# A change to a kernel

A Trainium2 kernel in raw Bass. Each change is traced through the code before it is run; then its result is given, and at the end why.

## The inputs

From the reference program:

~~~python
D_MODEL = 1024
BATCH = 1
SEQ = 512
DEPTH = 1
DEC_BATCH = 8
DEC_SEQ = 16
PAST_LEN = 512
CHUNK = 64
N_MEM = 256
EPS = 1e-6
GDN_HEADS = 4
GDN_DK = 128
GDN_DV = 128
GDN_CONV = 4
GDN_QK = GDN_HEADS * GDN_DK
GDN_V = GDN_HEADS * GDN_DV
GDN_CONV_DIM = 2 * GDN_QK + GDN_V
SC_DIM = 256
SC_GROUPS = 4
SC_CONV = 3
SB_HEADS = 4
SB_DH = 64
SB_W = SB_HEADS * SB_DH
SB_BLOCK = 128
D_MIX = GDN_V + SC_DIM + SB_W
IN_SIZES = (GDN_QK, GDN_QK, GDN_V, GDN_V, GDN_HEADS, GDN_HEADS,
            SC_DIM, SC_DIM, SC_DIM, SB_W, SB_W, SB_W)
D_IN = 2 * GDN_QK + 2 * GDN_V + 2 * GDN_HEADS + 3 * SC_DIM + 3 * SB_W
MEM_HEADS = 4
MEM_DH = 128
MEM_W = MEM_HEADS * MEM_DH
D_FF = 2816
FFN_CONV = 3
kernel_name = "hybrid_streaming_encoder_step"
F32 = jnp.float32
~~~

The reference program's inputs, by name, type and shape:

~~~text
x_prompt: float32 [1, 512, 1024]
x_sample: float32 [8, 16, 1024]
mem_prompt: float32 [1, 256, 1024]
state_gdn: float32 [1, 8, 4, 128, 128]
cache_gdn_conv: float32 [1, 8, 3, 1536]
cache_sc_conv: float32 [1, 8, 2, 256]
cache_sb_k: float32 [1, 8, 512, 4, 64]
cache_sb_v: float32 [1, 8, 512, 4, 64]
cache_mem_k: float32 [1, 8, 256, 4, 128]
cache_mem_v: float32 [1, 8, 256, 4, 128]
cache_ffn_conv: float32 [1, 8, 2, 2816]
norm_mix_g: float32 [1, 1024]
w_in: float32 [1, 1024, 3592]
gdn_conv_w: float32 [1, 4, 1536]
gdn_A_log: float32 [1, 4]
gdn_dt_bias: float32 [1, 4]
gdn_norm_g: float32 [1, 128]
sc_conv_w: float32 [1, 3, 256]
sc_norm_g: float32 [1, 256]
sb_norm_g: float32 [1, 256]
w_mix_out: float32 [1, 1024, 1024]
norm_mem_g: float32 [1, 1024]
mem_in_norm_g: float32 [1, 1024]
w_mq: float32 [1, 1024, 512]
w_mk: float32 [1, 1024, 512]
w_mv: float32 [1, 1024, 512]
mq_norm_g: float32 [1, 128]
mk_norm_g: float32 [1, 128]
w_mo: float32 [1, 512, 1024]
norm_ffn_g: float32 [1, 1024]
w_gate: float32 [1, 1024, 2816]
w_up: float32 [1, 1024, 2816]
ffn_conv_w: float32 [1, 3, 2816]
w_down: float32 [1, 2816, 1024]
~~~

## The kernel

This version passes the check below. Parts that the changes do not touch are left out, as marked.

~~~python
import concourse.bass as bass
from concourse import mybir
from contextlib import ExitStack
import math
F32 = mybir.dt.float32
F32R = mybir.dt.float32r
ALU = mybir.AluOpType
ACT = mybir.ActivationFunctionType
AX = mybir.AxisListType
P = 128
D_MODEL, SEQ, DEC_BATCH, DEC_SEQ, PAST_LEN = 1024, 512, 8, 16, 512
KD = D_MODEL // P
TOK = SEQ + DEC_BATCH * DEC_SEQ
PT = SEQ // P
NT = TOK // P
HALF = TOK // 2
N_MEM, EPS = 256, 1e-6
HEADS, DK = 4, 128
GDN_DIM = 3 * HEADS * DK
SC_DIM, SB_W, SB_DH = 256, 256, 64
# ... lines 21 to 29 left out
BLK = 2048
LEVELS = 7
# ... lines 32 to 43 left out
EARLY = 1152
ARENA = 16512
R0 = ARENA
R1 = R0 + NT * D_MODEL * 4
R2 = R1 + 2 * KD * TOK * 4
RF = R2 + 5 * BLK * 4
R3 = R2 + 6 * BLK * 4
CQ = R3 + 16 * TOK * 4
KT = CQ + 2 * TOK * 4
YB = KT + 2 * TOK * 4
TILE = 2048
# ... lines 55 to 61 left out
def hybrid_step(nc, A, O):
    ctx = ExitStack()
    with ctx:
        at_r5 = [R5]
        def at(name, shape, offset, dt=F32):
            return nc.alloc_sbuf_tensor_at(name, shape, dt, offset=offset)
        def keep(name, shape, dt=F32):
            n = 4
            for s in shape[1:]:
                n *= s
            t = at(name, shape, at_r5[0], dt)
            at_r5[0] += (n + 31) // 32 * 32
            return t
        def sem(name):
            return ctx.enter_context(nc.semaphore(name))
        def spread(ap, axis, shape):
            return ap.unsqueeze(axis).to_broadcast(shape)
        xres = at("xres", [P, NT, D_MODEL], R0)
        mhi = at("mhi", [P, KD, N_MEM], EARLY, F32R)
        memT = at("memT", [P, KD, N_MEM], RF)
        mlo = at("mlo", [P, KD, N_MEM], RF, F32R)
        scr = [at(f"scr{n}", [P, HEADS, P], R0 + 2048 * n) for n in range(10)]
        att_a = [at(f"att_a{n}", [P, 640], R0 + 5152 * n) for n in range(DEEP)]
        att_m = [at(f"att_m{n}", [P, 648], R0 + 5152 * n + 2560 if n < 3 else MEMV) for n in range(DEEP)]
# ... lines 86 to 89 left out
        SLOT = (EARLY, EARLY + 4096, EARLY + 8192, MEMV - 4096, RF, RF + 4096,
# ... lines 91 to 95 left out
        XT = [at(f"XT{n}", [P, HEADS, P], EARLY + TILE * n) for n in range(NT)]
        qkD = [at(f"qkD{n}", [P, HEADS, P], EARLY + TILE * (NT + n) if n < 2 else RF + TILE * (n - 2)) for n in range(NT)]
        LT = [at(f"LT{n}", [P, HEADS, P], R5 + TILE * n) for n in range(NT)]
        BT = TILE // 2
        XTb = [at(f"XTb{n}", [P, HEADS, BLOCK], R0 + TILE * (1, 1, 3, 3, 5)[n] + BT * (n % 2)) for n in range(NT)]
        Xb = [at(f"Xb{n}", [P, HEADS, BLOCK], MEMV - 4096 + BT * n if n < PT else R0 + TILE * 5 + BT) for n in range(NT)]
        lmb = [at(f"lmb{n}", [P, HEADS, BLOCK], MEMV + BT * n if n < PT else CQ + BT * (n - PT)) for n in range(LM_RING)]
        stS = at("stS", [P, DEC_BATCH, HEADS, P], R1 + 20480)
        stP = [at(f"stP{n}", [P, HEADS, P], R1 + 20480 + 16384 + 2048 * n) for n in range(2)]
        mkraw = [at(f"mkraw{n}", [P, 2, 512], R1 + 12288 + 4096 * n if n < 7 else EARLY) for n in range(DEC_BATCH)]
        kmT = [at(f"kmT{n}", [P, HEADS, N_MEM], EARLY + 4096 * n if n < 3 else R5 + 3328 + 4096 * (n - 3) if n < 5
                  else R1 + 4096 * (n - 5)) for n in range(DEC_BATCH)]
# ... lines 108 to 114 stand in the diff
        mxlo = at("mxlo", [P, KD, TOK], R1, F32R)
        sqA = [at(f"sqA{n}", [P, TOK], EARLY + 2560 * n if n < 4 else RF + 2560 * (n - 4) if n < 7 else SLOT[3]) for n in range(8)]
        sumrow = at("sumrow", [P, TOK], EARLY + 4 * 2560)
        qdiag = [at(f"qdiag{n}", [P, HEADS, P], EARLY + TILE * n) for n in range(2)]
# ... lines 119 to 126 left out
        cq = at("cq", [P, 2, TOK], CQ)
        cq_odd = [at(f"cq_odd{n}", [P, SEQ], o) for n, o in enumerate((R0 + 18016, R3 + 38912))]
# ... lines 129 to 132 left out
        xhi = at("xhi", [P, KD, TOK], R0, F32R)
        xlo = at("xlo", [P, KD, TOK], R3 + KD * TOK * 4, F32R)
        SQX = (0, 1, 2, 1)
        mrow = [at(f"mrow{n}", [P, D_MODEL], CQ + 4096 * n) for n in range(2)]
# ... lines 137 to 150 left out
        pz = [at(f"pz{n}", [P, HEADS, 2, P], RF + 2 * TILE * n) for n in range(2)]
        act = at("act", [P, FT, TOK], R3)
        half_block = KD // 2
        S_HI = [EARLY + 5120 * n for n in range(3)] + [R0 + 14848]
# ... lines 155 to 157 left out
        v1, v2, v3 = [at(f"v{n + 1}", [P, HALF], (RF + 3 * TILE, R0 + 12288, R0 + 13568)[n]) for n in range(3)]
        lead_hi, lead_lo = [at(f"lead_{n}", [P, LEAD, TOK], R0 + LEAD * TOK * 4 * i, F32R) for i, n in enumerate(("hi", "lo"))]
        first_hi, first_lo = [at(f"first_{n}", [P, FIRST, TOK], EARLY + FIRST * TOK * 4 * i, F32R) for i, n in enumerate(("hi", "lo"))]
        ckv = keep("ckv", [P, NT, 512])
        yc = keep("yc", [P, 2, TOK])
        scC = at("scC", [P, 2, TOK], at_r5[0] - 2 * TOK * 4)
        w8pad = at("w8pad", [P, KD, 32], MEMV)
        memkT = keep("memkT", [P, HEADS, N_MEM])
        assert at_r5[0] == MEMV
        memv = keep("memv", [P, 2, 512])
        at_cb = at_r5[0]
        cb = [keep(f"cb{n}", [P, 672]) for n in range(2)]
        LTb = [at(f"LTb{n}", [P, HEADS, BLOCK], at_cb + BT * n) for n in range(NT)]
        smp_v, smp_kb, smp_kd = [at(f"smp_{n}", [P, HEADS, P], o) for n, o in
                                 (("v", at_cb), ("kb", at_cb + 2688), ("kd", RF + 3 * TILE))]
        xn3 = [at(f"xn3{n}", [P, D_MODEL], at_r5[0] - 2 * 2688 - 4096 * (2 - n)) for n in range(2)]
# ... lines 174 to 185 stand in the diff
        thi = {n: at(f"thi_{n}", [P, 3, half_block, P], o[1], F32R) for n, o in T_AT.items()}
        S_LO.append(at_r5[0])
        slo = [at(f"slo{n}", [P, half_block, HALF], o, F32R) for n, o in enumerate(S_LO)]
        sraw = [at(f"sraw{n}", [P, half_block, HALF], o) for n, o in enumerate(S_LO)]
        xq = {(0, 0): at("xq11", [P, half_block, HALF], RF), (0, 1): at("xq12", [P, half_block, HALF], at_ones),
              (1, 0): at("xq21", [P, half_block, HALF], R3 + 51200), (1, 1): at("xq22", [P, half_block, HALF], R3 + 46080)}
        bident = keep("bident", [P, BLOCK])
        newm = keep("newm", [P, 224])
        newi = keep("newi", [P, 224])
        own8 = keep("own8", [P, DEC_BATCH])
        add4 = keep("add4", [P, 8])
        lanes = keep("lanes", [P, LANES])
        epsc = keep("epsc", [P, 1])
        nA = keep("nA", [P, HEADS])
# ... lines 200 to 206 left out
        stat = keep("stat", [P, 3, 40])
        gains = keep("gains", [P, 2, KD])
        mstat = keep("mstat", [P, 4, NT, HEADS])
        qscale = keep("qscale", [P, 2, NT, HEADS])
        gba = keep("gba", [P, NT, 8])
        beta = keep("beta", [P, NT, HEADS])
        gdec = keep("gdec", [P, NT, HEADS])
        gtmp = keep("gtmp", [P, 4, NT, HEADS])
        gcs = keep("gcs", [P, NT, 4, HEADS])
# ... lines 216 to 221 stand in the diff
        etot = keep("etot", [P, NT, HEADS])
        etotS = keep("etotS", [P, HEADS, DEC_BATCH])
        cst = keep("cst", [P, 12, 27])
        scst = keep("scst", [P, 2, 18])
# ... lines 226 to 229 left out
        assert at_r5[0] <= 229344, at_r5[0]
        bank = [ctx.enter_context(nc.psum_tensor(f"bank{b}", [P, 512], F32)) for b in range(8)]
        bank_full = [sem(f"bank_full{b}") for b in range(8)]
        bank_free = [sem(f"bank_free{b}") for b in range(8)]
        w_loaded = [sem(f"w_loaded{n}") for n in range(3)]
        s = {n: sem(n) for n in (
# ... lines 236 to 242 stand in the diff
            "max_ready", "prob_ready", "om_hi", "qz_ready", "ffn_conv", "ffn_silu", "ahi_ready",
            "alo_ready", "out_sb", "out_mk", "out_mv", "out_rows", "out_frows", "out_pstate", "out_sstate",
            "quarters", "s_raw", "s_hi", "s_lo", *[f"t{n}_{k}" for n in ("raw", "hi", "lo") for k in ("gate", "up")],
            "rows_kept", "rows_back", "tap_ready", "out_y", "dve_chain", "act_chain", "pool_chain")}
        def flat(t):
            return t[:, :, :].rearrange("p a b -> p (a b)")
# ... lines 249 to 259 left out
        def last_level(i):
            return LEVELS - 2 if i < PT else SAMPLE_LEVELS - 1
# ... lines 262 to 265 left out
        def tri(i):
            return uptri if i < PT else up16
# ... lines 268 to 278 left out
        def filled(eng, key):
            b, n = use[key]
            eng.wait_ge(bank_full[b], n)
            return b
        def evacuated(eng, key):
            b, n = use[key]
# ... lines 285 to 287 left out
        def items_at(e):
            return [n if 0 <= n < NI else None for n in (e, e - 2, e - 3, e - 4)]
# ... lines 290 to 294 left out
        def passed(eng, key):
            kind, what = ends[key]
            if kind == "bank":
                filled(eng, what)
            else:
                eng.wait_ge(s["kstep"], what)
# ... lines 301 to 336 left out
        NI = 20
# ... lines 338 to 340 left out
        GN = (4, 5, 6, 7, 0, 1, 2, 3)
# ... lines 342 to 357 left out
        def _(pe):
# ... lines 359 to 368 left out
            def done(ins, key):
                ins.then_inc(bank_full[use[key][0]], 1)
# ... lines 371 to 432 left out
            def down(name, half, blks, left, tiles, ready=None, behind=lambda i: None, cut=lo_cut):
# ... lines 434 to 437 left out
                for i in blks:
                    cut(pe, i)
                    wh, wl = wv(whi, i), wv(wlo, i)
                    for kk in range(blocks[i][1]):
                        if ready:
                            ready(half, k)
                        hi, lo = left(half, k)
# ... lines 445 to 458 left out
            def rows_tiles(name, half, blks, left, ts):
# ... lines 460 to 462 left out
                for i in blks:
# ... lines 464 to 466 left out
                    for b, t in zip(bs, ts):
                        tt = slice(t * P, (t + 1) * P)
                        for kk in range(blocks[i][1]):
                            hi, lo = left(half, k + kk)
# ... lines 471 to 513 left out
            def turn_probs(n):
# ... lines 515 to 517 left out
                lo = 640 - nb * P
# ... lines 519 to 576 left out
            def ready_x(h, k):
# ... lines 578 to 589 left out
                if k == 7:
# ... lines 591 to 593 left out
                    for t in range(NT):
                        ins = T.transpose(bank[b][:, 8 * t:8 * t + 8], rx[0:8, t * P:(t + 1) * P], ident[0:8, 0:8])
# ... lines 596 to 603 left out
            for h in range(2):
                b = take(("gates", h))
# ... lines 606 to 610 left out
                done(ins, ("gates", h))
            def turn_gates():
                evacuated(pe, ("gates", 0))
                evacuated(pe, ("gates", 1))
                pe.wait_ge(s["add4_ready"], 1)
                b = take(("gates", 2))
                for t in range(NT):
                    ins = T.matmul(bank[b][:, 8 * t:8 * t + 8], gT[:, t * P:(t + 1) * P], add4[:, :], start=True, stop=True)
                done(ins, ("gates", 2))
            def turn_keys():
                for t in range(NT):
                    evacuated(pe, ("ck", 0, t))
                for hp in range(2):
                    for g, ts in enumerate(((0, 1, 2, 3), (4,))):
                        b = take(("kT", hp, g))
                        for j, t in enumerate(ts):
                            ins = T.transpose(bank[b][:, j * P:(j + 1) * P], ckv[:, t, hp * P:(hp + 1) * P], ident[:, :])
# ... lines 628 to 639 left out
            def norm_columns():
# ... lines 641 to 643 left out
                for t in range(NT):
                    ins = T.matmul(bank[b][:, 8 * t:8 * t + 8], sumrow[:, t * P:(t + 1) * P],
                                   ident[:, :].rearrange("p (g r) -> p g r", r=32)[:, :, 0:2], start=True, stop=True)
                done(ins, ("norms", 0))
            ring[0] = "woven"
            for u, (name, i, c, h) in enumerate(UNITS):
# ... lines 650 to 667 left out
                    turn_values(back)
                if valued is not None:
                    values(valued)
# ... lines 671 to 676 stand in the diff
                if i == PT:
                    T.matmul(bank[b][:, 8:8 + HEADS * DEC_BATCH], ones[:, :], flat(gown), start=True, stop=True)
                done(T.matmul(bank[b][:, 4:8], (ones if i < PT else same16)[:, :], gdec[:, i, :],
# ... lines 680 to 686 stand in the diff
                    b = take((name, i))
                    for h in range(HEADS):
                        ins = T.matmul(bank[b][:, h * P:(h + 1) * P], qkvz[:, 4 + h, tt], qkvz[:, f0 + h, tt],
                                       start=True, stop=True)
                    done(ins, (name, i))
# ... lines 692 to 698 stand in the diff
            decay_rows(0)
            for i in range(NT):
                if i > 0:
# ... lines 702 to 735 left out
            def turn_vk(i):
                tt = slice(i * P, (i + 1) * P)
                for name, f0 in (("Vt", 8), ("Kt", 4)):
                    b = take((name, i))
                    for h in range(HEADS):
                        ins = T.transpose(bank[b][:, h * P:(h + 1) * P], qkvz[:, f0 + h, tt], ident[:, :])
# ... lines 742 to 749 left out
            for i in range(PT):
                evacuated(pe, ("dX", LEVELS - 2, i))
                b = take(("X", LEVELS - 2, i))
                for h in range(HEADS):
                    ins = T.transpose(packed(b)[upper, h, :], XT[i][upper, h, upper], ident[upper, upper])
                done(ins, ("X", LEVELS - 2, i))
            turn_vk(0)
            for i in range(PT):
                evacuated(pe, ("X", LEVELS - 2, i))
                b = take(("Y", LEVELS - 1, i))
                for h in range(HEADS):
                    ins = T.matmul(packed(b)[lower, h, :], LT[i][upper, h, lower], Xb[i][upper, h, :], start=True, stop=True)
                done(ins, ("Y", LEVELS - 1, i))
            for i in range(PT):
                evacuated(pe, ("Y", LEVELS - 1, i))
                b = take(("dX", LEVELS - 1, i))
                for h in range(HEADS):
                    ins = T.matmul(packed(b)[upper, h, :], Xb[i][lower, h, :], XT[i][lower, h, lower], start=True, stop=True)
                done(ins, ("dX", LEVELS - 1, i))
            def w_part(i):
                evacuated(pe, ("dX", (LEVELS if i < PT else SAMPLE_LEVELS) - 1, i))
# ... lines 771 to 1087 left out
        def _(sp):
# ... lines 1089 to 1202 left out
            for i in range(B_DN[0][0] + 2, NB):
                load_w(i)
                if i == B_DN[0][0] + 2:
                    passed(sp, ("dn", 0, LEAD - 1))
# ... lines 1207 to 1218 left out
        def _(pool):
# ... lines 1220 to 1228 left out
            G.memset(ones[:, :], 1.0).then_inc(s["ones_ready"], 1)
            link(G.memset(ident[:, :], 0.0))
            sel(out=ident[:, :], in_=ident[:, :], compare_op=ALU.not_equal, fill=1.0, base=0, pattern=[[-1, P]],
                channel_multiplier=1).then_inc(s["ident_ready"], 1)
            def cut_lo(i):
                pool.wait_ge(s["w_hi_ready"], i + 1)
                G.tensor_tensor(wv(wlo, i), wv(wraw, i), wv(whi, i).bitcast(F32), ALU.subtract)\
# ... lines 1236 to 1238 left out
            link(G.tensor_tensor(add4[:, :], ident[:, 0:8], ident[:, 32:40], ALU.add))
            link(G.tensor_tensor(add4[:, :], add4[:, :], ident[:, 64:72], ALU.add))
            G.tensor_tensor(add4[:, :], add4[:, :], ident[:, 96:104], ALU.add).then_inc(s["add4_ready"], 1)
# ... lines 1242 to 1256 left out
            sel(out=uptri[:, :], in_=ones[:, :], compare_op=ALU.is_ge, fill=0.0, base=0, pattern=[[1, P]],
# ... lines 1258 to 1266 left out
            link(sel(out=s64, in_=s64, compare_op=ALU.is_ge, fill=0.0, base=0, pattern=[[-64, 2], [0, 64]],
                     channel_multiplier=1))
            link(sel(out=s64, in_=s64, compare_op=ALU.is_ge, fill=0.0, base=63, pattern=[[64, 2], [0, 64]],
# ... lines 1270 to 1275 stand in the diff
            for l in range(1, LEVELS):
                m = 1 << l
# ... lines 1278 to 1283 left out
            for l in range(LEVELS):
                up = lmask[:, l + 1, :] if l < LEVELS - 1 else uptri[:, :]
                link(G.tensor_tensor(lmask[:, l, :], up, lmask[:, l, :], ALU.subtract))
            link(G.tensor_copy(lmask[lower, 0:LEVELS - 1, upper], lmask[lower, 0:LEVELS - 1, lower]))
            link(G.tensor_copy(bident[upper, :], ident[upper, upper]))
            link(G.tensor_copy(bident[lower, :], ident[lower, lower]))
            link(G.tensor_tensor(newi[:, 0:P], same16[:, :], up16[:, :], ALU.subtract))
            for q in range(1, 8):
                link(G.tensor_tensor(newi[:, 0:16], newi[:, 0:16], newi[:, 16 * q:16 * q + 16], ALU.add))
            link(G.tensor_copy(newm[0:64, 96:112], newi[0:64, 0:16]))
            link(G.tensor_copy(newm[64:P, 112:128], newi[64:P, 0:16]))
            G.tensor_scalar(newi[:, :], newm[:, :], -1.0, 1.0, ALU.mult, ALU.add).then_inc(s["consts"], 1)
            past = [n for n in range(NI) if not is_sample(n)]
# ... lines 1297 to 1302 left out
            def decays(i):
                pool.wait_ge(s["dt_ready"], i + 1)
                if i >= 2:
                    pool.wait_ge(s["lt_ready"], i - 1)
                G.tensor_tensor(scr[8 + i % 2][:, :, :], scr[4 + i % 2][:, :, :],
                                spread(tri(i)[:, :], 1, [P, HEADS, P]), ALU.mult).then_inc(s["dtu_ready"], 1)
            def level_mask(n):
                l, i = LM_ORDER[n]
                if n >= LM_RING:
                    filled(pool, ("Y",) + LM_ORDER[n - LM_RING])
                G.tensor_tensor(lmb[n % LM_RING][:, :, :], LTb[i][:, :, :], spread(lmask[:, l, upper], 1, [P, HEADS, BLOCK]),
                                ALU.mult).then_inc(s["lm_ready"], 1)
# ... lines 1315 to 1324 stand in the diff
            for i in range(NT):
                if i + 1 < NT:
                    decays(i + 1)
                pool.wait_ge(s["lb_ready"], i + 1)
                link(G.tensor_tensor(XTb[i][:, :, :], LTb[i][:, :, :], spread(lmask[:, 0, upper], 1, [P, HEADS, BLOCK]), ALU.mult))
                G.tensor_tensor(XTb[i][:, :, :], spread(bident[:, :], 1, [P, HEADS, BLOCK]), XTb[i][:, :, :], ALU.subtract)\
# ... lines 1331 to 1341 left out
            passed(pool, B_SB)
# ... lines 1343 to 1347 left out
            for h in range(HEADS):
                if h >= 2:
                    filled(pool, ("dSs", h - 2, 1))
                G.tensor_tensor(vmask[h % 2][:, :, :], spread(smp_vn[:, h, :], 1, [P, DEC_BATCH, P]),
                                spread(own8[:, :], 2, [P, DEC_BATCH, P]), ALU.mult).then_inc(s["vm_ready"], 1)
            for n, f in enumerate(GN):
# ... lines 1354 to 1356 left out
                G.tensor_tensor(mxlo[:, f, :], mixed(f), mxhi[:, f, :].bitcast(F32), ALU.subtract)\
                    .then_inc(s["ylo_ready"], 1)
            passed(pool, B_MV[1])
# ... lines 1360 to 1365 left out
            for k in range(2):
                G.tensor_tensor(xq[0, k][:, :, :], quarter(hhi, 0, k).bitcast(F32), quarter(hlo, 0, k).bitcast(F32), ALU.add)\
                    .then_inc(s["quarters"], 1)
            def weight_sums(kind, j):
                i, t = gu_block(kind, j), traw[kind]
                pool.wait_ge(w_loaded[i % 3], 16 * (i // 3 + 1))
                passed(pool, gu_block(kind, j - 1))
                w = wv(wraw, i)
                G.tensor_tensor(t[:, 0], corner(w, 0, 1), corner(w, 0, 0), ALU.subtract)
                G.tensor_tensor(corner(w, 0, 1), corner(w, 1, 1), corner(w, 0, 1), ALU.subtract).then_inc(s["traw_" + kind], 1)
                pool.wait_ge(s["traw_" + kind], 2 * seventh(kind, j) - 1)
                link(G.tensor_tensor(t[:, 1], corner(w, 1, 1), t[:, 0], ALU.subtract))
                G.tensor_tensor(t[:, 2], corner(w, 1, 0), t[:, 1], ALU.subtract).then_inc(s["traw_" + kind], 1)
# ... lines 1379 to 1383 left out
        def _(act_e):
# ... lines 1385 to 1391 left out
            def cut_hi(i):
# ... lines 1393 to 1395 left out
                elif i >= 2:
                    passed(e, i - 2)
# ... lines 1398 to 1404 left out
            def rstd(col, n=1, width=D_MODEL, sem="rstd_ready"):
                link(V(stat[:, 1, col:col + n], stat[:, 0, col:col + n], ACT.Ln, bias=epsc[:, :], scale=1.0 / width))
                V(stat[:, 2, col:col + n], stat[:, 1, col:col + n], ACT.Exp, scale=-0.5).then_inc(s[sem], 1)
# ... lines 1408 to 1415 left out
            def token_hi(p):
                e.wait_ge(s[f"x_loaded{p}"], 16)
                for k in (2 * p, 2 * p + 1):
                    V(xhi[:, k, :], xT[:, k, :], ACT.Copy, scale=gains[:, 0, k:k + 1]).then_inc(s["xhi_ready"], 1)
# ... lines 1420 to 1440 left out
            V(rx[:, :], rx[:, :], ACT.Exp, scale=-0.5).then_inc(s["rx_ready"], 1)
# ... lines 1442 to 1447 left out
            for t in range(NT):
                b = filled(e, ("ck", 0, t))
                V(ckv[:, t, :], bank[b][:, :], ACT.Copy, scale=rcol[:, t:t + 1]).then_inc(bank_free[b], 1)
# ... lines 1451 to 1476 left out
            scale = SB_DH ** -0.5
            def sb_in(n):
# ... lines 1479 to 1486 left out
                for g, (c0, c1) in enumerate(((640 - w, 640),) if kind == "p" else ((0, 512), (512, 640))):
# ... lines 1488 to 1490 left out
                    V(att_m[n % DEEP][:, c0:c1], z, ACT.Sigmoid, scale=-scale).then_inc(bank_free[b], 1)
# ... lines 1492 to 1497 left out
            def to_sbuf_half(dst, key, h):
                b = filled(e, key)
# ... lines 1500 to 1533 left out
            def values_out(n):
                x = SB_ITEMS[n][1]
                if x >= 2:
                    passed(e, ("av", n - 2))
                b = filled(e, ("ov", n))
                V(ovs[x % 2][:, :], bank[b][:, 0:P], ACT.Copy).then_inc(bank_free[b], 1)
            for u, (name, i, c, h) in enumerate(UNITS):
                if c == 0 and h == 0:
                    cut_hi(i + 1)
                key, ct = (name, c, h), (u - 8) // 2
# ... lines 1544 to 1548 left out
                if name == "sC":
                    to_sbuf_half(scC[:, c, :], key, h)
                elif name != "sx":
# ... lines 1552 to 1555 left out
                    conv_half(ct, key, h)
# ... lines 1557 to 1575 left out
            e.preload_act_table_set(LN_EXP)
            def decay_source(i):
# ... lines 1578 to 1587 stand in the diff
            link(V(gtmp[:, 1], gtmp[:, 3], ACT.Abs))
            link(V(gtmp[:, 1], gtmp[:, 1], ACT.Exp, scale=-1.0))
            V(gtmp[:, 1], gtmp[:, 1], ACT.Ln, bias=ones[:, 0:1])
            V(nA[:, :], alog[:, :], ACT.Exp).then_inc(s["gates_act"], 1)
            b = filled(e, ("norms", 0))
            V(lnr[:, :, :, :].rearrange("p t h e -> p (t h e)"), bank[b][:, 0:8 * NT], ACT.Ln, bias=epsc[:, :]).then_inc(bank_free[b], 1)
            z_out(1)
            e.wait_ge(s["gates"], 1)
            filled(e, ("z", NI - 1, 0))
# ... lines 1597 to 1603 stand in the diff
                for g in range(2):
                    ins = V(LTb[i][half64(g), :, :], LT[i][half64(g), :, half64(g)], ACT.Copy)
                ins.then_inc(s["lb_ready"], 1)
            for i in range(NT):
# ... lines 1608 to 1614 left out
                ins.then_inc(s["small_exp"], 1)
                e.wait_ge(s["dif_ready"], i + 1)
                V(scr[4 + i % 2][:, :, :], scr[4 + i % 2][:, :, :], ACT.Exp).then_inc(s["dt_ready"], 1)
                if i >= 2:
                    e.wait_ge(s["lt_ready"], i - 1)
                b = filled(e, ("grow", i))
                V(scr[6 + i % 2][:, :, :], quad(b), ACT.Exp).then_inc(bank_free[b], 1)
                if i + 2 < NT:
                    decay_source(i + 2)
# ... lines 1624 to 1629 stand in the diff
            blocks_out(PT)
            for l, i in LM_ORDER:
                b = filled(e, ("Y", l, i))
# ... lines 1633 to 1640 left out
            for i in range(PT):
                b = filled(e, ("X", LEVELS - 2, i))
                V(Xb[i][upper, :, :], packed(b)[upper, :, :], ACT.Copy).then_inc(bank_free[b], 1)
            for i in range(PT):
                b = filled(e, ("Y", LEVELS - 1, i))
                V(Xb[i][lower, :, :], packed(b)[lower, :, :], ACT.Copy, scale=-1.0).then_inc(bank_free[b], 1)
# ... lines 1647 to 1650 left out
            def w_part(i):
                b = filled(e, ("wT", i))
                if i < PT:
                    ins = V(scr[6 + i % 2][:, :, :], quad(b), ACT.Copy, scale=-1.0)
                else:
                    for n in range(2):
                        ins = V(apart(apart_w[:, n, :, :], n), apart(quad(b), n), ACT.Copy, scale=-1.0)
# ... lines 1658 to 1664 left out
            def group_rms(n):
                if n >= 2:
                    e.wait_ge(s["y_ready"], n - 1)
                for h in range(2):
                    b = filled(e, ("gn", n, h))
                    V(rG[n % 2][:, h * HALF:(h + 1) * HALF], bank[b][:, 0:HALF], ACT.Ln, bias=epsc[:, :],
                      scale=1.0 / (DK if GN[n] < 4 else SB_DH)).then_inc(bank_free[b], 1)
                evacuated(e, ("gn", n, 1))
                V(rG[n % 2][:, :], rG[n % 2][:, :], ACT.Exp, scale=-0.5).then_inc(s["rf_ready"], 1)
# ... lines 1674 to 1749 left out
            V(qscale[:, 1], qscale[:, 0], ACT.Exp, scale=-0.5).then_inc(s["qroot_ready"], 1)
# ... lines 1751 to 1817 left out
            def first_tap(ct):
# ... lines 1819 to 1825 left out
                V(out[:, SEQ:TOK].rearrange("p (b t) -> p b t", b=DEC_BATCH), conv_s(t)[:, :, first:first + DEC_SEQ],
                  ACT.Copy, scale=w).then_inc(s["tap_ready"], 1)
# ... lines 1828 to 1881 left out
        def _(dve):
# ... lines 1883 to 1908 left out
            def hidden_lo(k):
                dve.wait_ge(s["hhi_ready"], k + 1)
                V.tensor_tensor(hlo[:, k, :], xT[:, k, :], hhi[:, k, :].bitcast(F32), ALU.subtract).then_inc(s["hlo_ready"], 1)
            def token_lo(k):
                dve.wait_ge(s["xhi_ready"], k + 1)
                V.scalar_tensor_tensor(out=xlo[:, k, :], in0=xT[:, k, :], scalar=gains[:, 0, k:k + 1],
                                       in1=xhi[:, k, :].bitcast(F32), op0=ALU.mult, op1=ALU.subtract).then_inc(s["xlo_ready"], 1)
# ... lines 1916 to 1968 left out
            def conv(t, out, w, taps, state, npads, taken=None):
# ... lines 1970 to 1978 left out
                for k in range(1 if taken else 0, taps):
# ... lines 1980 to 1983 left out
                    else:
                        V.scalar_tensor_tensor(out=out[:, 0:SEQ], in0=a, scalar=w[:, k:k + 1], in1=out[:, 0:SEQ],
                                               op0=ALU.mult, op1=ALU.add)
                        ins = V.scalar_tensor_tensor(out=os, in0=bb, scalar=w[:, k:k + 1], in1=os,
                                                     op0=ALU.mult, op1=ALU.add)
# ... lines 1989 to 2026 left out
            def weights(n):
# ... lines 2028 to 2042 left out
                link(V.tensor_tensor_scan(mr, mr, ones[:, 0:1].to_broadcast([P, w]), 1.0, ALU.mult, ALU.mult))
                V.tensor_tensor(a[:, 640 - w:640], a[:, 640 - w:640], m[:, 641 - w:641], ALU.mult)\
                    .then_inc(s["A_ready"], 1)
            def beta_decay():
                dve.wait_ge(s["gates_act"], 2)
                link(V.tensor_scalar(gtmp[:, 0], gtmp[:, 0], 1.0, None, ALU.add))
                V.reciprocal(beta[:, :, :], gtmp[:, 0])
                link(V.tensor_scalar(gtmp[:, 2], gtmp[:, 3], 0.0, None, ALU.max))
                link(V.tensor_tensor(gtmp[:, 2], gtmp[:, 2], gtmp[:, 1], ALU.add))
                link(V.scalar_tensor_tensor(out=gdec[:, :, :], in0=gtmp[:, 2], scalar=-1.0,
                                            in1=spread(nA[:, :], 1, [P, NT, HEADS]), op0=ALU.mult, op1=ALU.mult))
                V.tensor_tensor(gown[:, :, :], spread(gdec[:, PT, :], 2, [P, HEADS, DEC_BATCH]),
                                spread(own8[:, :], 1, [P, HEADS, DEC_BATCH]), ALU.mult).then_inc(s["gates"], 1)
            def log_norms():
                evacuated(dve, ("norms", 0))
                link(V.tensor_tensor(ratio[:, :, :], lnr[:, :, :, 1], lnr[:, :, :, 0], ALU.subtract))
                V.tensor_scalar(lnr[:, :, :, 0], lnr[:, :, :, 0], -0.5, -0.5 * math.log(DK), ALU.mult, ALU.add)
# ... lines 2060 to 2066 stand in the diff
                    cut_lo(i + 1)
                if u == 1:
                    b = filled(dve, ("gates", 2))
                    V.tensor_copy(flat(gba), bank[b][:, 0:8 * NT]).then_inc(bank_free[b], 1)
                    evacuated(dve, ("gates", 2))
                    V.tensor_tensor(gtmp[:, 3], gba[:, :, 4:8], spread(dtb[:, :], 1, [P, NT, HEADS]), ALU.add)\
                        .then_inc(s["gates_act"], 1)
# ... lines 2074 to 2077 left out
                if u in EVENT_AT and EVENT_AT[u] < NI:
# ... lines 2079 to 2083 left out
            beta_decay()
            log_norms()
# ... lines 2086 to 2093 stand in the diff
                b = filled(dve, ("gcol", i))
                link(V.tensor_tensor(gcs[:, i, 0, :], bank[b][:, 0:4], lnr[:, i, :, 1], ALU.subtract))
                V.tensor_tensor(gcs[:, i, 3, :], bank[b][:, 0:4], lnr[:, i, :, 1], ALU.add)
                V.tensor_tensor(gcs[:, i, 2, :], bank[b][:, 4:8], gcs[:, i, 0, :], ALU.subtract)
                if i < PT:
                    ins = V.tensor_copy(gcs[:, i, 1, :], bank[b][:, 4:8])
                else:
                    ins = V.tensor_copy(flat(etotS), bank[b][:, 8:8 + HEADS * DEC_BATCH])
                ins.then_inc(bank_free[b], 1)
                b = filled(dve, ("grow", i))
                if i >= 2:
                    dve.wait_ge(s["dtu_ready"], i - 1)
                for h in range(HEADS):
                    ins = V.tensor_scalar(scr[4 + i % 2][:, h, :], bank[b][:, h * P:(h + 1) * P], gcs[:, i, 0, h:h + 1], RMAX,
                                          ALU.subtract, ALU.min)
                ins.then_inc(s["dif_ready"], 1)
            def turn_blocks(i, first=True):
                if first:
                    dve.wait_ge(s["xt0_ready"], i + 1)
                V.transpose(flat(Xb[i]), flat(XTb[i])).then_inc(s["xb_ready"], 1)
# ... lines 2114 to 2119 stand in the diff
                V.tensor_tensor(bege[:, i, :], bege[:, i, :], beta[:, i, :], ALU.mult)
                dve.wait_ge(s["dtu_ready"], i + 1)
                d = scr[8 + i % 2][:, :, :]
# ... lines 2123 to 2129 left out
                b = filled(dve, ("brow", i))
                V.tensor_tensor(LT[i][:, :, :], LT[i][:, :, :], quad(b), ALU.mult).then_inc(bank_free[b], 1)
                evacuated(dve, ("grow", i))
# ... lines 2133 to 2138 left out
            def vk_part(i):
# ... lines 2140 to 2143 left out
                V.tensor_tensor(slots[0][:, :, :], quad(b), spread(beta[:, i, :], 2, [P, HEADS, P]), ALU.mult)\
                    .then_inc(bank_free[b], 1)
                b = filled(dve, ("Kt", i))
                V.tensor_tensor(slots[1][:, :, :], quad(b), spread(bege[:, i, :], 2, [P, HEADS, P]), ALU.mult)\
                    .then_inc(s["kd_ready"], 1)
                V.tensor_tensor(slots[2][:, :, :], quad(b), spread(kdec[:, i, :], 2, [P, HEADS, P]), ALU.mult)\
                    .then_inc(bank_free[b], 1)
            gate_yb(0, 0)
            for n, (l, i) in enumerate(LM_ORDER):
# ... lines 2153 to 2159 left out
                if l < last_level(i):
                    V.tensor_tensor(XTb[i][:, :, :], XTb[i][:, :, :], packed(b), ALU.subtract).then_inc(bank_free[b], 1)
# ... lines 2162 to 2165 left out
                for g in range(2):
                    ins = V.tensor_tensor(XT[i][half64(g), :, half64(g)], XTb[i][half64(g), :, :], packed(b)[half64(g), :, :],
                                          ALU.subtract)
# ... lines 2169 to 2172 left out
            for i in range(PT):
                b = filled(dve, ("dX", LEVELS - 1, i))
# ... lines 2175 to 2188 left out
            def sample_state(h):
                for g in range(2):
                    b = filled(dve, ("dSs", h, g))
                    for j in range(4):
                        bt = 4 * g + j
                        ins = V.scalar_tensor_tensor(out=stS[:, bt, h, :], in0=stS[:, bt, h, :], scalar=etotS[:, h, bt:bt + 1],
                                                     in1=bank[b][:, j * P:(j + 1) * P], op0=ALU.mult, op1=ALU.add)
# ... lines 2196 to 2233 left out
            def add_res(name, half, t):
                b = filled(dve, (name, half, t))
                c = slice(512 * half, 512 * half + 512)
                V.tensor_tensor(xres[:, t, c], xres[:, t, c], bank[b][:, :], ALU.add).then_inc(bank_free[b], 1)
# ... lines 2238 to 2299 left out
            def om_part(i):
# ... lines 2301 to 2303 left out
                V.tensor_tensor(omlo[:, :, c], quad(b), omhi[:, :, c].bitcast(F32), ALU.subtract).then_inc(bank_free[b], 1)
# ... lines 2305 to 2360 left out
            def act_lo(n):
                half, k = divmod(n, FT)
                dve.wait_ge(s["ahi_ready"], n + 1)
                hi, lo = act_slots(n)
                V.tensor_tensor(lo, act[:, k, :], hi.bitcast(F32), ALU.subtract).then_inc(s["alo_ready"], 1)
            def token_sums():
# ... lines 2367 to 2379 left out
                V.tensor_tensor(raw[3], x(0, 1), raw[1], ALU.subtract).then_inc(s["s_raw"], 4)
# ... lines 2381 to 2385 left out
            def weight_sums(kind, j):
# ... lines 2387 to 2393 left out
                V.tensor_tensor(corner(w, 0, 1), corner(w, 1, 1), corner(w, 0, 1), ALU.subtract).then_inc(s["traw_" + kind], 1)
                dve.wait_ge(s["traw_" + kind], 2 * seventh(kind, j) - 1)
                link(V.tensor_tensor(t[:, 1], corner(w, 1, 1), t[:, 0], ALU.subtract))
                V.tensor_tensor(t[:, 2], corner(w, 1, 0), t[:, 1], ALU.subtract).then_inc(s["traw_" + kind], 1)
# ... lines 2398 to 2562 left out
~~~

## The check

Each version is built for the chip and then run in the instruction-level simulator with its race detector on. The run must end, and the outputs must be finite and agree with the reference within bounds. A version can fail by a data race, a semaphore race, a deadlock, NaN or inf, wrong values, a read of memory that it has not written, or a refusal by the build. The simulator fills memory that was never written with NaN and refuses most reads of bytes that still belong to an earlier tile.

## Change 1, to the kernel above

~~~diff
--- before.py
+++ after.py
@@ -108,7 +108,10 @@
         vmask = [at(f"vmask{n}", [P, DEC_BATCH, P], R5 + 4096 * n) for n in range(2)]
         apart_q, apart_w = [at("apart_q", [P, 2, HEADS, P], R1), at("apart_w", [P, 2, HEADS, P], R1 + 2 * TILE)]
         smp_vn, smp_o = [at(f"smp{n}", [P, HEADS, P], R1 + TILE * (4 + n)) for n in range(2)]
-        rsrc = [[at(f"rsrc{n}{m}", [P, HEADS, P], CQ + TILE * (2 * n + m)) for m in range(2)] for n in range(2)]
+        rhi = [[at(f"rhi{n}{m}", [P, HEADS, P], CQ + TILE * (2 * n + m), F32R) for m in range(2)] for n in range(2)]
+        RLO = ((CQ + 4 * TILE, R0), (RF + 3 * TILE, R0 + 2 * TILE))
+        rlo = [[at(f"rlo{n}{m}", [P, HEADS, P], RLO[n][m], F32R) for m in range(2)] for n in range(2)]
+        rraw = [at(f"rraw{n}", [P, HEADS, P], RLO[n][0]) for n in range(2)]
         sqG = [at(f"sqG{n}", [P, TOK], CQ + TOK * 4 * n) for n in range(2)]
         rG = [at(f"rG{n}", [P, TOK], KT + TOK * 4 * n) for n in range(2)]
         mxhi = at("mxhi", [P, KD, TOK], R3 + 4 * TOK * 4, F32R)
@@ -174,12 +177,13 @@
         junk3 = at("junk3", [P, D_MODEL], at_r5[0] - 2 * 2688)
         ident = keep("ident", [P, P])
         ones = keep("ones", [P, P])
+        ones_r = keep("ones_r", [P, P], F32R)
         uptri = keep("uptri", [P, P])
         up16 = keep("up16", [P, P])
         same16 = keep("same16", [P, P])
         same64 = keep("same64", [P, P])
         lmask = keep("lmask", [P, LEVELS, P])
-        at_ones = at_r5[0] - (5 + LEVELS) * P * 4
+        at_ones = at_r5[0] - (6 + LEVELS) * P * 4
         T_AT = {"gate": (R0, R0 + 6144), "up": (RF, at_ones)}
         traw = {n: at(f"traw_{n}", [P, 3, half_block, P], o[0]) for n, o in T_AT.items()}
         tlo = {n: at(f"tlo_{n}", [P, 3, half_block, P], o[0], F32R) for n, o in T_AT.items()}
@@ -216,6 +220,7 @@
         lnr = keep("lnr", [P, NT, HEADS, 2])
         pick = keep("pick", [P, 64])
         ratio = keep("ratio", [P, NT, HEADS])
+        ratio_hi, ratio_lo = [keep(f"ratio_{n}", [P, NT, HEADS], F32R) for n in ("hi", "lo")]
         gown = keep("gown", [P, HEADS, DEC_BATCH])
         kdec = keep("kdec", [P, NT, HEADS])
         bege = keep("bege", [P, NT, HEADS])
@@ -236,7 +241,7 @@
             "eps_ready", "ident_ready", "consts", "small_loaded", "gains_loaded", "w_first", "w_first_lo", *[f"x_loaded{n}" for n in range(X_PARTS)], "ones_ready", "xhi_ready", "xlo_ready", "sqx_ready", "sqs_ready", "rx_ready",
             "hf_ready", "hhi_ready", "hlo_ready", "mrow_loaded", "memT_loaded", "mem_hi", "mem_lo", "mk_rstd", "pz_ready", "rstd_ready", "xn_ready", "h_hi_ready",
             "w_hi_ready", "w_lo_ready", "w_lo_dve", "w8_ready", "add4_ready", "kstep", "conv_done", "cq_zeros", "sig_ready", "silu_done", "sq_ready",
-            "l2_ready", "ratio_act", "ratio_ready", "decay_row", "decay_src", "beta_src", "gates", "gates_act", "dif_ready", "dt_ready", "dtu_ready", "small_exp",
+            "l2_ready", "ratio_act", "ratio_sum", "ratio_hi", "ratio_ready", "decay_row", "decay_sum", "decay_hi", "decay_src", "beta_src", "gates", "gates_act", "dif_ready", "dt_ready", "dtu_ready", "small_exp",
             "lt_ready", "xt0_ready", "xb_ready", "xt_zero", "lb_ready", "lm_ready", "kd_ready", *[f"v_cache_loaded{n}" for n in range(DEC_BATCH)],
             *[f"k_cache_loaded{n}" for n in range(DEC_BATCH)], "yb_ready", "apart_zero", "apart_ready", "A_ready", "q_blocks", "past_ready", "st_loaded", "vm_ready", "sqf_ready", "rf_ready", "y_ready",
             "yhi_ready", "ylo_ready", "xres_loaded", "gm_loaded", "f_loaded", "qroot_ready", "qscale_ready",
@@ -671,6 +676,9 @@
                 if scored is not None:
                     scores(scored)
             ring[0] = "gdn"
+            def row_sums(b, i, m, key):
+                T.matmul(bank[b][:, :], ones_r[:, :], flat(rhi[i % 2][m]), start=True, stop=False)
+                done(T.matmul(bank[b][:, :], ones_r[:, :], flat(rlo[i % 2][m]), start=False, stop=True), key)
             def decay_rows(i):
                 b = take(("gcol", i))
                 T.matmul(bank[b][:, 0:4], (uptri if i < PT else up16)[:, :], gdec[:, i, :], start=True, stop=True)
@@ -680,7 +688,7 @@
                               start=True, stop=True), ("gcol", i))
                 pe.wait_ge(s["decay_src"], i + 1)
                 b = take(("grow", i))
-                done(T.matmul(bank[b][:, :], ones[:, :], flat(rsrc[i % 2][0]), start=True, stop=True), ("grow", i))
+                row_sums(b, i, 0, ("grow", i))
             def key_products(i):
                 tt = slice(i * P, (i + 1) * P)
                 for name, f0 in (("kk", 4), ("qk", 0)):
@@ -692,7 +700,7 @@
             def beta_rows(i):
                 pe.wait_ge(s["beta_src"], i + 1)
                 b = take(("brow", i))
-                done(T.matmul(bank[b][:, :], ones[:, :], flat(rsrc[i % 2][1]), start=True, stop=True), ("brow", i))
+                row_sums(b, i, 1, ("brow", i))
             for n in range(4):
                 fill()
             pe.wait_ge(s["gates"], 1)
@@ -1270,6 +1278,7 @@
                      channel_multiplier=-1))
             sel(out=own8[:, :], in_=own8[:, :], compare_op=ALU.is_ge, fill=0.0, base=DEC_SEQ - 1,
                 pattern=[[DEC_SEQ, DEC_BATCH]], channel_multiplier=-1)
+            G.tensor_copy(ones_r[:, :], ones[:, :])
             link(G.memset(pick[:, :], 0.0))
             G.memset(pick[:, 32:33], 1.0)
             G.tensor_copy(lmask[:, 0, :], ident[:, :])
@@ -1315,10 +1324,13 @@
             def beta_source(i):
                 if i >= 2:
                     filled(pool, ("brow", i - 2))
-                G.tensor_tensor(rsrc[i % 2][1][:, :, :], spread(ident[:, :], 1, [P, HEADS, P]),
-                                spread(ratio[:, i, :], 2, [P, HEADS, P]), ALU.mult).then_inc(s["beta_src"], 1)
+                for out, r in ((rhi, ratio_hi), (rlo, ratio_lo)):
+                    ins = G.tensor_tensor(out[i % 2][1][:, :, :], spread(ident[:, :], 1, [P, HEADS, P]),
+                                          spread(r[:, i, :].bitcast(F32), 2, [P, HEADS, P]), ALU.mult)
+                ins.then_inc(s["beta_src"], 1)
             pool.wait_ge(s["ratio_ready"], 1)
             filled(pool, ("z", NI - 1, 0))
+            passed(pool, ("av", NI - 1))
             beta_source(0)
             beta_source(1)
             decays(0)
@@ -1578,10 +1590,13 @@
                 if i >= 2:
                     filled(e, ("grow", i - 2))
                 for h in range(HEADS):
-                    V(rsrc[i % 2][0][:, h, :], tri(i)[:, :], ACT.Copy, scale=gdec[:, i, h:h + 1])
+                    V(rraw[i % 2][:, h, :], tri(i)[:, :], ACT.Copy, scale=gdec[:, i, h:h + 1])
                 for h in range(HEADS):
                     ins = V(qdiag[i % 2][:, h, :], ident[:, :], ACT.Copy, scale=lnr[:, i, h, 0:1])
                 ins.then_inc(s["decay_row"], 1)
+            def decay_hi(i):
+                e.wait_ge(s["decay_sum"], i + 1)
+                V(rhi[i % 2][0][:, :, :], rraw[i % 2][:, :, :], ACT.Copy).then_inc(s["decay_hi"], 1)
             evacuated(e, ("gates", 2))
             e.wait_ge(s["gates_act"], 1)
             V(gtmp[:, 0], gba[:, :, 0:4], ACT.Exp, scale=-1.0)
@@ -1597,7 +1612,11 @@
             e.wait_ge(s["l2_ready"], 1)
             decay_source(0)
             V(ratio[:, :, :], ratio[:, :, :], ACT.Exp, scale=-0.5).then_inc(s["ratio_act"], 1)
+            decay_hi(0)
+            e.wait_ge(s["ratio_sum"], 1)
+            V(ratio_hi[:, :, :], ratio[:, :, :], ACT.Copy).then_inc(s["ratio_hi"], 1)
             decay_source(1)
+            decay_hi(1)
             z_out(2)
             def blocks_out(i):
                 e.wait_ge(s["lt_ready"], i + 1)
@@ -1624,6 +1643,8 @@
                 z_out(3 + i)
                 if i >= 1:
                     blocks_out(i - 1)
+                if i + 2 < NT:
+                    decay_hi(i + 2)
                 if i == 3:
                     cut_hi(B_SB)
             cut_hi(B_OUT[0][0])
@@ -2060,7 +2081,11 @@
                 V.tensor_scalar(lnr[:, :, :, 1], lnr[:, :, :, 1], -0.5, None, ALU.mult).then_inc(s["l2_ready"], 1)
             def query_norm(i):
                 dve.wait_ge(s["decay_row"], i + 1)
-                V.tensor_tensor(rsrc[i % 2][0][:, :, :], rsrc[i % 2][0][:, :, :], qdiag[i % 2][:, :, :], ALU.add)                    .then_inc(s["decay_src"], 1)
+                V.tensor_tensor(rraw[i % 2][:, :, :], rraw[i % 2][:, :, :], qdiag[i % 2][:, :, :], ALU.add).then_inc(s["decay_sum"], 1)
+            def decay_lo(i):
+                dve.wait_ge(s["decay_hi"], i + 1)
+                V.tensor_tensor(rlo[i % 2][0][:, :, :], rraw[i % 2][:, :, :], rhi[i % 2][0][:, :, :].bitcast(F32), ALU.subtract)\
+                    .then_inc(s["decay_src"], 1)
             for u, (name, i, c, h) in enumerate(UNITS):
                 ct = (u - 8) // 2
                 if c == 0 and h == 0:
@@ -2086,8 +2111,13 @@
             query_norm(0)
             dve.wait_ge(s["ratio_act"], 1)
             V.scalar_tensor_tensor(out=ratio[:, :, :], in0=ratio[:, :, :], scalar=DK ** 0.5, in1=beta[:, :, :],
-                                   op0=ALU.mult, op1=ALU.mult).then_inc(s["ratio_ready"], 1)
+                                   op0=ALU.mult, op1=ALU.mult).then_inc(s["ratio_sum"], 1)
+            decay_lo(0)
+            dve.wait_ge(s["ratio_hi"], 1)
+            V.tensor_tensor(ratio_lo[:, :, :], ratio[:, :, :], ratio_hi[:, :, :].bitcast(F32), ALU.subtract)\
+                .then_inc(s["ratio_ready"], 1)
             query_norm(1)
+            decay_lo(1)
             dve.wait_ge(s["out_sb"], 64)
             passed(dve, ("av", NI - 1))
             def decay_part(i):
@@ -2114,6 +2144,8 @@
             decay_part(0)
             for i in range(NT):
                 tt = slice(i * P, (i + 1) * P)
+                if 2 <= i + 1 < NT:
+                    decay_lo(i + 1)
                 if i + 1 < NT:
                     decay_part(i + 1)
                 dve.wait_ge(s["small_exp"], i + 1)
~~~

### Trace

1. Hunks in order.
- `rsrc` becomes `rhi` (F32R, CQ..CQ+8192). `rlo` is added at CQ+8192, R0, RF+6144 and R0+4096. `rraw[n]` shares bytes with `rlo[n][0]`.
- `ones_r` is kept after `ones`, and `at_ones` uses 6+LEVELS.
- `ratio_hi` and `ratio_lo` are kept. Four semaphores are new: `ratio_sum`, `ratio_hi`, `decay_sum`, `decay_hi`.
- PE: `row_sums` runs two accumulating matmuls for `grow` and `brow`.
- Pool: copy to `ones_r`; `beta_source` writes hi and lo; new `passed(pool, ("av", NI - 1))`.
- ACT: `decay_source` writes `rraw`; `decay_hi(0)`, `decay_hi(1)`, `decay_hi(i+2)`; `ratio_hi` copy.
- DVE: `query_norm` works on `rraw`; `decay_lo`; `ratio_lo`; `decay_lo(i+1)` in the loop.

2. Addresses. R0=16512, R1=36992, R2=77952, RF=118912, R3=127104, CQ=168064, KT=173184, YB=178304. `rlo[0][0]` is 176256..178304 and ends exactly at YB. `rlo[1][0]` is 125056..127104 and ends exactly at R3. `rlo[0][1]` is R0..R0+2048 and `rlo[1][1]` is R0+4096..R0+6144. `XTb` uses R0+2048, R0+6144 and R0+10240; the active `scr[4]` to `scr[9]` start at R0+8192. `qkD[4]` ends at RF+6144. These live tiles are disjoint.

3. Does the kept space shift anything? `ones_r` adds 512 bytes and the two ratios 96 each, 704 in all. From `ones` to the end of `lmask` there are now 1+1+4+7=13 blocks of 512, matching `(6 + LEVELS)`. `thi["up"]` takes 3*4*128*4=6144 bytes, inside 6656. The 5120-byte `slo` placed after `lmask` keeps its distance to every tile kept between `lmask` and `ratio_hi`, and later tiles such as `cst` move 192 bytes further out. The total needs R5, LANES and lines 200 to 206, which are left out, so `<= 229344` cannot be formed.

4. Is each operand legal? `ones_r`, `rhi` and `rlo` are each written under an F32R name before the matmul: Pool copies `ones_r`, ACT writes `rhi[..][0]`, DVE writes `rlo[..][0]`, and Pool writes both `[..][1]`. Both matmul operands are F32R. Vector-side reads use `.bitcast(F32)`. No Pool operand is in PSUM, and 512 fp32 columns fill one bank. `start=True, stop=False` followed by `start=False, stop=True` accumulates, and `done` sits only on the second matmul. MATMULs complete in program order, as the Trainium skill's TensorE page states, so that increment covers both.

5. Is `ones_r` ready? It is copied from `ones` after several linked Pool instructions. Linked instructions and the `consts` increment follow it. The PE uses `uptri` and `same16`, built in the same setup, in `gcol` just before. The PE wait on `consts` is in lines left out; `ones_r` has the same standing as those masks.

6. First trips of the decay handshake. ACT: `decay_source(0)` gives `decay_row`=1, then `ratio_act`=1, then `decay_hi(0)` waits `decay_sum`>=1. DVE: `query_norm(0)` gives `decay_sum`=1, waits `ratio_act`, gives `ratio_sum`=1, and `decay_lo(0)` waits `decay_hi`>=1. ACT supplies that, waits `ratio_sum`>=1, gives `ratio_hi`=1, then runs `decay_source(1)` and `decay_hi(1)`. DVE writes `ratio_lo`, gives `ratio_ready`, then runs `query_norm(1)` for `decay_sum`=2 and `decay_lo(1)` for `decay_src`=2. No cycle appears.

7. Does DVE read its own unfinished write? `decay_lo` reads the `rraw` written by `query_norm`; the path goes through `decay_sum`, ACT, then the wait on `decay_hi`. `ratio_lo` reads `ratio` through `ratio_sum`, ACT, `ratio_hi`. The in-place subtract has identical input and output patterns, so each element is read before it is replaced.

8. Loop counts. `decay_hi(i + 2)` runs at i=0,1,2 for tiles 2,3,4; `decay_lo(i + 1)` runs at i=1,2,3 for the same tiles. At i=0, ACT finishes `decay_source(2)`, `z_out(3)`, then waits `decay_sum`>=3. DVE's `query_norm(2)` belongs to trip 0 but stands in lines left out. At i=1, DVE waits `decay_hi`>=3, already due from ACT's trip 0, and gives `decay_src`=3 for `decay_rows(2)`. At i=3, `decay_lo(4)` brings `decay_src` to 5.

9. Can `decay_hi` close a cycle through the blocks? ACT trip i runs `blocks_out(i - 1)` before `decay_hi(i + 2)`. A DVE `turn_blocks(i - 1)` ahead of `query_norm(i + 2)` is therefore fed. A `turn_blocks(i)` ahead of it would hang, but its call site is not printed. `decay_rows(i)` now also depends on `z_out(i + 1)`: tile 2 needs `z_out(3)`, which the four early `fill()` calls plausibly cover. Later fills are unseen. The printed lines show no cycle.

10. Are bytes reused too early? `decay_source(i)` for i>=2 waits `filled(e, ("grow", i - 2))`, so the PE has finished `rhi` and `rlo` of that parity before `rraw` is overwritten. `decay_hi` comes later on the same queue behind that wait. `beta_source` waits `filled(pool, ("brow", i - 2))` before both parts, and its increment sits on the second Pool instruction. A core's share of the second write follows its share of the first, and completion needs all eight cores.

11. R0 overlaps `att_a[0]`, `att_m[0]` and `att_a[1]`. `passed(pool, ("av", NI - 1))` orders the new lo writes after the last attention product, the same wait DVE uses before `decay_part`. CQ+8192 lies in the tail of the KT region; ACT writes it after `filled(e, ("z", NI - 1, 0))`, the guard that Pool uses for its writes in the same region.

12. RF+6144 is the upper half of the slot at RF+4096. ACT writes `rraw[1]` in `decay_source(1)`, behind `z` of the last item. Could a V cache there still be read by a late `av`? Stages sit at e, e-2, e-3, e-4, so four items may be unfinished. The slot's contents and the item order are in lines left out. The first group of the last item guards the KT bytes, which suits a prompt item at the end, and a prompt item reads no cache. This stays open without a demonstrated overlap.

13. Values. Hi plus lo restores nearly the fp32 value, and multiplying by ident or by `ones_r` is exact. Only the lo part's rounding is lost, so `grow` and `brow` stay close to the former results.

14. Weighing. No printed line yields a certain fault. The riskiest new access is `rraw[1]` at RF+6144; `filled(e, ("z", NI - 1, 0))` is one visible guard ahead of it. After it come a possible cycle around `decay_hi(i + 2)` and the unseen space total. The counts, aliases and widened `at_ones` agree, so the forecast is a pass, with a data race as the main alternative.

Verdict before the run: it passes the check (chance of passing: 71 in 100).

### Result

The version passed the check. It also gave the right result on a Trainium2 chip.

## Why change 1 passed

A near version read memory that it had not written, or went out of bounds:

~~~text
RuntimeError: Attempt to read data for sbuf tensor ones_r_267 (id: 224) accessed memory that's potentially conflicting with
  - ones_266 (line 67, 
~~~

From that version to this one:

~~~diff
--- before.py
+++ after.py
@@ -178,5 +178,5 @@
         ident = keep("ident", [P, P])
         ones = keep("ones", [P, P])
-        ones_r = at("ones_r", [P, P], at_r5[0] - P * 4, F32R)
+        ones_r = keep("ones_r", [P, P], F32R)
         uptri = keep("uptri", [P, P])
         up16 = keep("up16", [P, P])
@@ -184,5 +184,5 @@
         same64 = keep("same64", [P, P])
         lmask = keep("lmask", [P, LEVELS, P])
-        at_ones = at_r5[0] - (5 + LEVELS) * P * 4
+        at_ones = at_r5[0] - (6 + LEVELS) * P * 4
         T_AT = {"gate": (R0, R0 + 6144), "up": (RF, at_ones)}
         traw = {n: at(f"traw_{n}", [P, 3, half_block, P], o[0]) for n, o in T_AT.items()}
@@ -1279,4 +1279,5 @@
             sel(out=own8[:, :], in_=own8[:, :], compare_op=ALU.is_ge, fill=0.0, base=DEC_SEQ - 1,
                 pattern=[[DEC_SEQ, DEC_BATCH]], channel_multiplier=-1)
+            G.tensor_copy(ones_r[:, :], ones[:, :])
             link(G.memset(pick[:, :], 0.0))
             G.memset(pick[:, 32:33], 1.0)
~~~

The new matmuls in `row_sums` need a stationary operand typed F32R, and `ones` is F32. The easiest break is therefore the memory behind the name `ones_r`. Here `ones_r = keep("ones_r", [P, P], F32R)` gives it 512 bytes per partition of its own, and `G.tensor_copy(ones_r[:, :], ones[:, :])` writes them under that name. Because that tile sits between `ones` and `lmask`, `at_ones` has to step back 13 blocks to start at `ones` again, which `(6 + LEVELS) * P * 4` does.

The near version placed `ones_r` with `at(...)` at `at_r5[0] - P * 4`, exactly on `ones`, and had no copy. Only `G.memset(ones[:, :], 1.0)` had written those bytes. Its message says a read of `ones_r` touched memory conflicting with `ones`. The reader is likely the first `T.matmul(bank[b][:, :], ones_r[:, :], ...)`; the message does not name the instruction. The deciding rule is the checker's, from the stated check and the message: most reads, a matmul's read of `ones_r` included, must be made under the tile that last wrote the bytes.

Elsewhere, `passed(pool, ("av", NI - 1))` keeps Pool's writes at R0 behind the attention tiles. The waits on `decay_sum`, `decay_hi` and `decay_src` order each decay split, and those on `ratio_sum`, `ratio_hi` and `ratio_ready` order the split of `ratio`.

The trace in hindsight. The forecast was right. Step 4 decided it, with "Pool copies `ones_r`", and step 3 confirmed the 13 blocks. Step 2 is false in "These live tiles are disjoint": `XTb[4]` at R0+10240 has the same start as `scr[5]`, R0+2048*5. That sharing is in the passing kernel too, and the new `rlo` tiles miss both. Step 12's "four items may be unfinished" counts the stages: with stages at e, e-2, e-3 and e-4, item e-1 is also between two of them, but PE runs `turn_values(back)` and `values(valued)` before `scores(scored)`, so the count of four still holds. The other addresses and counts recount correctly. Steps 3, 5, 8, 9 and 12 rest in part on left-out lines: the space total, the `consts` wait, where `query_norm(2)` and `turn_blocks` are called, and the item order behind RF+6144. The pass settles the build's space check and shows no hang and no race reported in the simulator; the chip run gave right values. Step 14's main alternative, a data race, with `rraw[1]` as the riskiest access, was not reported in this version.

To carry over. When a matmul operand needs a second dtype under a second name, check that its bytes are written under that name before the first read, and that it has its own bytes if the first tile is still read afterwards, as `ones` is here. Then recount every offset, such as `at_ones`, computed back across the inserted tile.
